# Attention phase software-pipelined by one step: two transposed-probability buffers, two output banks, and the w_out load split in two

A Trainium2 kernel in raw Bass, reviewed for correctness before it was run.

## The reference

~~~python
import jax, jax.numpy as jnp
from jax import lax
import numpy as np
D_MODEL = 1024
BATCH = 1
SEQ = 1024
DEPTH = 1
DEC_BATCH = 1
DEC_SEQ = 256
PAST_LEN = 128
D_MIX = D_MODEL
HEAD_DIM = 64
D_ATTN = D_MIX // 2
N_HEADS = D_ATTN // HEAD_DIM
N_KV_HEADS = 2
Q_PER_KV = N_HEADS // N_KV_HEADS
D_KV = N_KV_HEADS * HEAD_DIM
D_CONV = D_MIX - D_ATTN
CONV_WIDTH = 31
CONV_PAD = CONV_WIDTH // 2
D_IN = D_ATTN + 2 * D_KV + 2 * D_CONV
N_EXPERTS = 16
CAPACITY_FACTOR = 2
D_EXPERT = D_MODEL
GRID_W = 64
ROPE_THETA = 10000.0
ROPE_AXIS_DIM = HEAD_DIM // 2
Q_BLOCK = 128
EPS = 1e-6
kernel_name = "hybrid_conformer_axialgqa_ec_moe_encoder"
def rms_norm(x, g):
    xf = x.astype(jnp.float32)
    y = xf * lax.rsqrt(jnp.mean(xf * xf, axis=-1, keepdims=True) + EPS)
    return (y * g.astype(jnp.float32)).astype(x.dtype)
def layer_norm(x, g, b):
    xf = x.astype(jnp.float32)
    mu = jnp.mean(xf, axis=-1, keepdims=True)
    xc = xf - mu
    y = xc * lax.rsqrt(jnp.mean(xc * xc, axis=-1, keepdims=True) + EPS)
    return (y * g.astype(jnp.float32) + b.astype(jnp.float32)).astype(x.dtype)
def axial_rope_tables(s):
    n_rows = s // GRID_W
    rr, cc = jnp.meshgrid(jnp.arange(n_rows), jnp.arange(GRID_W), indexing='ij')
    row = rr.reshape(-1).astype(jnp.float32)
    col = cc.reshape(-1).astype(jnp.float32)
    inv = ROPE_THETA ** (-jnp.arange(0, ROPE_AXIS_DIM, 2, dtype=jnp.float32) / ROPE_AXIS_DIM)
    ang = jnp.concatenate([row[:, None] * inv, col[:, None] * inv], axis=-1)
    return jnp.cos(ang), jnp.sin(ang)
def apply_rope(x, cos, sin):
    xf = x.astype(jnp.float32)
    x1, x2 = xf[..., 0::2], xf[..., 1::2]
    c, s_ = cos[None, :, None, :], sin[None, :, None, :]
    out = jnp.stack([x1 * c - x2 * s_, x1 * s_ + x2 * c], axis=-1)
    return out.reshape(x.shape).astype(x.dtype)
def blocked_gqa_attention(q, k, v):
    b, s, _, d = q.shape
    nb = s // Q_BLOCK
    qb = q.reshape(b, nb, Q_BLOCK, N_KV_HEADS, Q_PER_KV, d).transpose(1, 0, 2, 3, 4, 5)
    scale = HEAD_DIM ** -0.5
    def one_block(qblk):
        sc = jnp.einsum('bqkgd,bskd->bkgqs', qblk, k).astype(jnp.float32) * scale
        p = jax.nn.softmax(sc, axis=-1)
        return jnp.einsum('bkgqs,bskd->bqkgd', p.astype(v.dtype), v)
    o = lax.map(one_block, qb)
    return o.transpose(1, 0, 2, 3, 4, 5).reshape(b, s, N_HEADS * d)
def conformer_conv(u, conv_w, conv_b, ln_g, ln_b):
    val, gate = jnp.split(u, 2, axis=-1)
    a = val * jax.nn.sigmoid(gate)
    y = lax.conv_general_dilated(a, conv_w, window_strides=(1,), padding=((CONV_PAD, CONV_PAD),),
                                 dimension_numbers=('NWC', 'WIO', 'NWC'), feature_group_count=D_CONV)
    y = layer_norm(y + conv_b, ln_g, ln_b)
    return jax.nn.silu(y)
def expert_choice_ffn(h, w_router, w_gate, w_up, w_down):
    b, s, d = h.shape
    t = h.reshape(-1, d)
    n = t.shape[0]
    cap = CAPACITY_FACTOR * n // N_EXPERTS
    aff = jax.nn.softmax((t @ w_router).astype(jnp.float32), axis=-1)
    g, idx = lax.top_k(aff.T, cap)
    xe = t[idx]
    hid = jax.nn.silu(jnp.einsum('ecd,edf->ecf', xe, w_gate)) * jnp.einsum('ecd,edf->ecf', xe, w_up)
    ye = jnp.einsum('ecf,efd->ecd', hid, w_down) * g[..., None].astype(t.dtype)
    out = jnp.zeros_like(t).at[idx.reshape(-1)].add(ye.reshape(-1, d))
    return out.reshape(b, s, d)
def encoder_layer(x, c, ada_w, ada_b, norm_mix, w_in, q_norm, k_norm, conv_w, conv_b,
                  conv_ln_g, conv_ln_b, w_out, norm_ffn, w_router, w_gate, w_up, w_down):
    b, s, _ = x.shape
    mod = jax.nn.silu(c) @ ada_w + ada_b
    shift1, scale1, gate1, shift2, scale2, gate2 = [m[:, None, :] for m in jnp.split(mod, 6, axis=-1)]
    h = rms_norm(x, norm_mix) * (1 + scale1) + shift1
    z = h @ w_in
    q, k, v, u = jnp.split(z, [D_ATTN, D_ATTN + D_KV, D_ATTN + 2 * D_KV], axis=-1)
    cos, sin = axial_rope_tables(s)
    q = apply_rope(rms_norm(q.reshape(b, s, N_HEADS, HEAD_DIM), q_norm), cos, sin)
    k = apply_rope(rms_norm(k.reshape(b, s, N_KV_HEADS, HEAD_DIM), k_norm), cos, sin)
    v = v.reshape(b, s, N_KV_HEADS, HEAD_DIM)
    attn_out = blocked_gqa_attention(q, k, v)
    conv_out = conformer_conv(u, conv_w, conv_b, conv_ln_g, conv_ln_b)
    mix = jnp.concatenate([attn_out, conv_out], axis=-1) @ w_out
    x = x + gate1 * mix
    h2 = rms_norm(x, norm_ffn) * (1 + scale2) + shift2
    x = x + gate2 * expert_choice_ffn(h2, w_router, w_gate, w_up, w_down)
    return x
def setup_inputs(seed: int = 0) -> dict:
    key = jax.random.key(seed)
    ks = jax.random.split(key, 24)
    f32 = jnp.float32
    nrm = lambda k, shape, sc: jax.random.normal(k, shape, f32) * sc
    D = D_MODEL
    return {
        "x_prompt": nrm(ks[0], (BATCH, SEQ, D), 1.0),
        "x_sample": nrm(ks[1], (DEC_BATCH, DEC_SEQ, D), 1.0),
        "c_prompt": nrm(ks[2], (BATCH, D), 1.0),
        "c_sample": nrm(ks[3], (DEC_BATCH, D), 1.0),
        "ada_w": nrm(ks[4], (DEPTH, D, 6 * D), 0.5 * D ** -0.5),
        "ada_b": nrm(ks[5], (DEPTH, 6 * D), 0.02),
        "norm_mix": 1.0 + nrm(ks[6], (DEPTH, D), 0.05),
        "w_in": nrm(ks[7], (DEPTH, D, D_IN), D ** -0.5),
        "q_norm": 1.0 + nrm(ks[8], (DEPTH, HEAD_DIM), 0.05),
        "k_norm": 1.0 + nrm(ks[9], (DEPTH, HEAD_DIM), 0.05),
        "conv_w": nrm(ks[10], (DEPTH, CONV_WIDTH, 1, D_CONV), CONV_WIDTH ** -0.5),
        "conv_b": nrm(ks[11], (DEPTH, D_CONV), 0.02),
        "conv_ln_g": 1.0 + nrm(ks[12], (DEPTH, D_CONV), 0.05),
        "conv_ln_b": nrm(ks[13], (DEPTH, D_CONV), 0.02),
        "w_out": nrm(ks[14], (DEPTH, D_MIX, D), D_MIX ** -0.5),
        "norm_ffn": 1.0 + nrm(ks[15], (DEPTH, D), 0.05),
        "w_router": nrm(ks[16], (DEPTH, D, N_EXPERTS), D ** -0.5),
        "w_gate": nrm(ks[17], (DEPTH, N_EXPERTS, D, D_EXPERT), D ** -0.5),
        "w_up": nrm(ks[18], (DEPTH, N_EXPERTS, D, D_EXPERT), D ** -0.5),
        "w_down": nrm(ks[19], (DEPTH, N_EXPERTS, D_EXPERT, D), D_EXPERT ** -0.5),
    }
def reference(x_prompt, x_sample, c_prompt, c_sample, ada_w, ada_b, norm_mix, w_in, q_norm, k_norm,
              conv_w, conv_b, conv_ln_g, conv_ln_b, w_out, norm_ffn, w_router, w_gate, w_up, w_down):
    y_prompt = x_prompt
    y_sample = x_sample
    for l in range(DEPTH):
        p = (ada_w[l], ada_b[l], norm_mix[l], w_in[l], q_norm[l], k_norm[l], conv_w[l], conv_b[l],
             conv_ln_g[l], conv_ln_b[l], w_out[l], norm_ffn[l], w_router[l], w_gate[l], w_up[l], w_down[l])
        y_prompt = encoder_layer(y_prompt, c_prompt, *p)
        y_sample = encoder_layer(y_sample, c_sample, *p)
    return (y_prompt, y_sample)
_drawn_inputs = setup_inputs
def setup_inputs(seed=0):
    import zlib
    import numpy as np
    out = dict(_drawn_inputs(seed))
    spreads = {}
    factors = {'ada_b': 3.94,
     'norm_mix': 6.786,
     'q_norm': 8.0,
     'k_norm': 8.0,
     'conv_b': 8.0,
     'conv_ln_g': 7.046,
     'conv_ln_b': 8.0,
     'norm_ffn': 5.212}
    for name, (base, spread) in spreads.items():
        noise = np.random.default_rng([zlib.crc32(name.encode()), seed]).standard_normal(out[name].shape)
        drawn = base * np.exp(spread * noise) if base else spread * noise
        out[name] = __import__('jax').numpy.asarray(drawn.astype(out[name].dtype))
    for name, factor in factors.items():
        out[name] = (out[name] * factor).astype(out[name].dtype)
    return out
~~~

## The kernel before

This version passed the check below.

Parts that the change does not touch are left out, as marked.

~~~python
from contextlib import ExitStack
import numpy as np
import concourse.bass as bass
from concourse import mybir
F32 = mybir.dt.float32
F32R = mybir.dt.float32r
U32 = mybir.dt.uint32
ACT = mybir.ActivationFunctionType
ALU = mybir.AluOpType
AX = mybir.AxisListType
P = 128
D = 1024
KC = D // P
SP_TOK, SS_TOK = 1024, 256
TOK = SP_TOK + SS_TOK
NT = TOK // P
NPAIR = NT // 2
HD = 64
NH = 8
NKV = 2
QPK = NH // NKV
DA = NH * HD
DKV = NKV * HD
DC = D - DA
CC = DC // P
TAPS = 31
PAD = TAPS // 2
D_IN = DA + 2 * DKV + 2 * DC
NQKV = DA + 2 * DKV
NE = 16
CAP_P = 2 * SP_TOK // NE
CAP_S = 2 * SS_TOK // NE
CAP = CAP_P + CAP_S
EPS = 1e-6
LOWEST = -1.0
A_PROMPT = PAD
A_SAMPLE = PAD + SP_TOK + 2 * PAD
A_LEN = A_SAMPLE + SS_TOK + PAD
A_ROW = A_LEN + 4
C_SAMPLE = SP_TOK + 2 * PAD
C_LEN = C_SAMPLE + SS_TOK
TAPS_FIRST = 7
TAPS_STEP = (TAPS - TAPS_FIRST) // (SP_TOK // P)
SHIFT1, SCALE1, GATE1, SHIFT2, SCALE2, GATE2 = (i * KC for i in range(6))
ADA_BLOCK = 512
ADA_FIRST = 2 * D // ADA_BLOCK
ADA_BLOCKS = 6 * D // ADA_BLOCK
ROW_C, ROW_NMIX, ROW_NFFN, ROW_CB, ROW_LG, ROW_LB, ROW_AB = 0, 16, 24, 32, 36, 40, 44
ROWS = ROW_AB + 48
def encoder_layer(nc, x_p, x_s, c_p, c_s, ada_w, ada_b, norm_mix, w_in, q_norm, k_norm, conv_w, conv_b,
                  ln_g, ln_b, w_out, norm_ffn, w_router, w_gate, w_up, w_down, rope_cos, rope_sin,
                  y_p, y_s):
    xn_p = nc.dram_tensor("xn_prompt", (SP_TOK, D), F32).ap()
    xn_s = nc.dram_tensor("xn_sample", (SS_TOK, D), F32).ap()
# ... lines 55 to 108 left out
    k_lo = put("k_lo", [P, NKV, TOK], F32R, Z2 + 51200)
    v_one = put("v_one", [P, NT, NKV, P], F32, Z2 + 61440)
    a_t = put("a_t", [P, CC, A_ROW], F32, Z2 + 71680)
    junk = put("junk", [P, D], F32, Z3 + 4096)
    qk = [put(f"qk{i}", [P, 10, HD], F32, Z3 + 8192 + 2560 * i) for i in range(2)]
    sq = put("sq", [P, 10, HD], F32, Z3 + 13312)
    rot1 = sq
    rot2 = put("rot2", [P, 10, HD], F32, Z3 + 15872)
    sig = put("sig", [P, 2, 2 * P], F32, Z3 + 18432)
    ada2 = [put(f"ada2_{i}", [P, KC, ADA_BLOCK], F32, Z1 + 32768 + 16384 * i) for i in range(3)]
    diag = put("diag", [P, 2, 4, P], F32, Z1 + 32768)
    c_t = put("c_t", [P, CC, C_LEN], F32, Z3)
    w_out_sb = put("w_out_sb", [P, KC, D], F32, Z1)
    probs = put("probs", [P, 2, SP_TOK], F32, Z1 + 32768)
    probs_t = put("probs_t", [P, KC, QPK, P], F32, Z1 + 40960)
    mix_t = put("mix_t", [P, CC, TOK], F32, Z1 + 57344)
    q_now = put("q_now", [P, 2, P], F32R, Z1 + 77824)
    rsum = put("rsum", [HD, QPK, P], F32, Z1 + 78848)
    sq_c = put("sq_c", [P, CC, 512], F32, Z1 + 32768)
    rt_c = put("rt_c", [P, 512], F32, Z1 + 40960)
    rs_c = put("rs_c", [P, 512], F32, Z1 + 43008)
    x_again = put("x_again", [P, 2, D], F32, Z1 + 32768)
    x1 = put("x1", [P, 2, D], F32, Z1 + 40960)
    xn2 = put("xn2", [P, 2, D], F32, Z1 + 49152)
    h2_t = put("h2_t", [P, 2, KC, 2 * P], F32, Z2 + 65536)
    logits_t = put("logits_t", [NE, TOK], F32, Z2 + 81920)
    aff = put("aff", [P, NT, NE], F32, Z3)
# ... lines 136 to 141 left out
    MC = 256
    NS = D // MC
# ... lines 144 to 154 left out
    with ExitStack() as ctx:
        two = [ctx.enter_context(nc.psum_tensor(f"banks{2 * i}", [P, 2, 512], F32)) for i in range(4)]
        def bank(k):
            return two[k // 2][:, k % 2, :]
        def sem(name):
            return ctx.enter_context(nc.semaphore(name))
# ... lines 161 to 165 left out
        wqkv_loaded = sem("wqkv_loaded")
        w_out_loaded = sem("w_out_loaded")
        x_loaded = sem("x_loaded")
        ident_made = sem("ident_made")
# ... lines 170 to 282 left out
        def group(p):
            return 1 if p == NPAIR - 1 else 0
        def x_rows(p):
            src = x_s[0] if group(p) else x_p[0, 2 * P * p:2 * P * (p + 1), :]
            return src.rearrange("(a q) d -> q a d", q=P)
        def a_cols(p):
            return A_SAMPLE if group(p) else A_PROMPT + 2 * P * p
        def attention_phases():
            n = 0
            for j in range(NKV):
                for t0, nt in ((0, SP_TOK // P), (SP_TOK // P, SS_TOK // P)):
                    yield j, t0, nt, n
                    n += nt
        phases = list(attention_phases())
        STEPS = sum(ph[2] for ph in phases)
        HEADS_ALL = STEPS * QPK
        def conv_slices(c, k):
            return a_t[:, c, k:k + C_LEN]
        block = ctx.enter_context(nc.Block())
        @block.sync
        def _(sp):
            for r, src, n in ((ROW_C, c_p[0], KC), (ROW_C + KC, c_s[0], KC), (ROW_NMIX, norm_mix[0], KC),
                              (ROW_NFFN, norm_ffn[0], KC), (ROW_CB, conv_b[0], CC), (ROW_LG, ln_g[0], CC),
                              (ROW_LB, ln_b[0], CC), (ROW_AB, ada_b[0], 6 * KC)):
                sp.dma_start(rows[r:r + n, :], src.rearrange("(k q) -> k q", q=P)).then_inc(rows_loaded, 16)
            sp.dma_start(taps_row[:, :], conv_w[0, :, 0, :]).then_inc(rows_loaded, 16)
            sp.dma_start(x_in[:, :, :], x_rows(0)).then_inc(x_loaded, 16)
            ada_view = ada_w[0].rearrange("(k q) (b n) -> b q k n", q=P, n=ADA_BLOCK)
            for b in range(ADA_FIRST):
# ... lines 312 to 321 left out
            sp.dma_start(w_in_sb[:, :, 0:NQKV], w_view[:, :, 0:NQKV]).then_inc(wqkv_loaded, 16)
            sp.dma_start(router[:, :, :], w_router[0].rearrange("(k q) e -> q k e", q=P)).then_inc(router_loaded, 16)
            for p in range(1, NPAIR):
                n = turn_at["x", p - 1] + 3
                sp.wait_ge(t_ready[n % 2], n // 2 + 1)
                sp.dma_start(x_in[:, :, :], x_rows(p)).then_inc(x_loaded, 16)
            sp.wait_ge(qkv_ready, 2 * NT)
            for b in range(ADA_FIRST, ADA_BLOCKS):
                i = b - ADA_FIRST
                if i >= 3:
                    sp.wait_ge(rows_ready, b - 2)
                sp.dma_start(ada2[i % 3][:, :, :], ada_view[b]).then_inc(ada_loaded[i % 3], 16)
            sp.dma_start(w_out_sb[:, :, :], w_out[0].rearrange("(k q) n -> q k n", q=P)).then_inc(w_out_loaded, 16)
            gate_view = w_gate[0].rearrange("e (k q) (s n) -> e s q k n", q=P, n=MC)
            up_view = w_up[0].rearrange("e (k q) (s n) -> e s q k n", q=P, n=MC)
            down_view = w_down[0].rearrange("e (k q) (s n) -> e s q k n", q=P, n=MC)
            for p in range(NPAIR):
                if p == 0:
                    sp.wait_ge(conv_out, 3 * CC)
                    sp.wait_ge(out_bank_free, STEPS + 1)
                else:
                    sp.wait_ge(x1_ready, 2 * p)
                sp.dma_start(x_again[:, :, :], x_rows(p)).then_inc(x_reloaded, 16)
                if p == 0:
                    for s in range(NS):
                        sp.dma_start(gate_w_sb[:, s], gate_view[0, s]).then_inc(gate_w_loaded[s], 16)
                        sp.dma_start(up_w_sb[:, s], up_view[0, s]).then_inc(up_w_loaded[s], 16)
                for a in range(2):
                    q = 2 * p + a
                    dst_y = y_s[0] if group(p) else y_p[0, 2 * P * p:2 * P * (p + 1)]
                    dst_n = xn_s if group(p) else xn_p[2 * P * p:2 * P * (p + 1)]
                    sp.wait_ge(x1_ready, q + 1)
                    sp.dma_start(dst_y[P * a:P * (a + 1), :], x1[:, a, :]).then_inc(y_stored[a], 16)
# ... lines 355 to 357 left out
            for s in range(NS):
                sp.dma_start(down_w_sb[:, s], down_view[0, s]).then_inc(down_w_loaded[s], 16)
            with sp.Fori(1, NE) as e:
                for s in range(NS):
                    m = 2 * s + 1
# ... lines 363 to 371 left out
        def _(pool):
# ... lines 373 to 380 left out
            pool.memset(a_t[:, :, A_SAMPLE + SS_TOK:A_ROW], 0.0).then_inc(fills_made, 1)
            pool.memset(v_one[:, :, :, HD:P], 1.0).then_inc(fills_made, 1)
            for q in range(NT):
                a = q % 2
# ... lines 385 to 396 left out
                last.then_inc(rot2_ready, 1)
            for n in (n_turns[0] - 2, n_turns[0] - 1):
                pool.wait_ge(t_free[n % 2], n // 2 + 1)
            pool.wait_ge(rows_ready, ADA_BLOCKS)
            def copy_q(n, h, t, head):
                if n is not None:
                    pool.wait_ge(scores_ready, n - 1)
                pool.tensor_copy(q_now[:, h % 2, :], q_st[:, t, head, :]).then_inc(q_copied, 1)
            j0, t0, _, _ = phases[0]
            copy_q(None, 0, t0, j0 * QPK)
            copy_q(None, 1, t0, j0 * QPK + 1)
            for i, (j, t0, nt, s0) in enumerate(phases):
                def ahead(step, t, nxt):
                    n = step * QPK
                    copy_q(n + 2, 2, t, j * QPK + 2)
                    copy_q(n + 3, 3, t, j * QPK + 3)
                    if nxt is not None:
                        nj, ntile = nxt
                        copy_q(n + 4, 0, ntile, nj * QPK)
                        copy_q(n + 5, 1, ntile, nj * QPK + 1)
                with pool.Fori(0, nt - 1) as r:
                    ahead(r + s0, r + t0, (j, r + t0 + 1))
                follow = (phases[i + 1][0], phases[i + 1][1]) if i + 1 < len(phases) else None
                ahead(s0 + nt - 1, t0 + nt - 1, follow)
            for q in range(NT):
                p, a = q // 2, q % 2
                pool.wait_ge(x_reloaded, 16 * (p + 1))
                pool.wait_ge(mix_gated, q + 1)
                pool.tensor_tensor(x1[:, a, :], x1[:, a, :], x_again[:, a, :], ALU.add).then_inc(x1_ready, 1)
            def fetch(e, n):
                pool.tensor_copy(i_now[:, 0:1], i_top_p[:, bass.ds(e, 1)]).then_inc(idx_copied, 1)
                pool.tensor_copy(i_now[0:CAP_S, 1:2], i_top_s[0:CAP_S, bass.ds(e, 1)]).then_inc(idx_copied, 1)
                pool.wait_ge(idx_copied, n)
                pool.sem_inc(pool_steps, 1)
                pool.indirect_dma_start(xg_p[:, :], None, xn_p, bass.IndirectOffsetOnAxis(i_now[:, 0:1], axis=0)).then_inc(gathered, 16)
                pool.indirect_dma_start(xg_s[:, :], None, xn_s, bass.IndirectOffsetOnAxis(i_now[0:CAP_S, 1:2], axis=0)).then_inc(gathered, 16)
            pool.wait_ge(top_ready, 4)
            pool.wait_ge(fills_made, 6)
            for a in range(2):
                pool.wait_ge(xn_stored[a], 16 * NPAIR)
                pool.wait_ge(y_stored[a], 16 * NPAIR)
            pool.sem_inc(ye_free, 1)
            fetch(0, 2)
            def expert(e, more):
# ... lines 441 to 444 left out
                pool.tensor_copy(i_now[0:CAP_S, 3:4], i_top_s[0:CAP_S, bass.ds(e, 1)]).then_inc(idx_copied, 1)
                pool.wait_ge(idx_copied, 4 * e + (6 if more else 4))
                pool.wait_ge(ye_ready, 4 * e + 5)
                pool.sem_inc(pool_steps, 1)
                pool.indirect_dma_start(y_p[0], bass.IndirectOffsetOnAxis(i_now[:, 2:3], axis=0), ye_p[:, :], None,
                                        compute_op=ALU.add).then_inc(scattered, 16)
                pool.indirect_dma_start(y_s[0], bass.IndirectOffsetOnAxis(i_now[0:CAP_S, 3:4], axis=0), ye_s[:, :], None,
                                        compute_op=ALU.add).then_inc(scattered, 16)
                pool.wait_ge(scattered, 32 * e + 32)
                pool.sem_inc(ye_free, 1)
            with pool.Fori(0, NE - 1) as e:
                expert(e, True)
            expert(NE - 1, False)
        @block.scalar
        def _(act):
# ... lines 460 to 488 left out
            def high_out(p, a):
                t = 2 * p + a
                for i in range(3):
                    n = turn_at["q", p, a] + i
                    act.wait_ge(t_ready[n % 2], n // 2 + 1)
                    if i < 2:
                        src = bank(n % 2)[0:HD, :].rearrange("d (h q) -> d h q", h=4)
                        last = act.activation(q_st[0:HD, t, 4 * i:4 * i + 4, :], src, ACT.Copy)
                    else:
                        src = bank(n % 2)[0:HD, 0:NKV * P].rearrange("d (j q) -> d j q", j=NKV)
                        act.activation(k_hi[0:HD, :, P * t:P * (t + 1)], src, ACT.Copy)
                        last = act.activation(k_hi[HD:P, :, P * t:P * (t + 1)], src, ACT.Copy)
                    last.then_inc(high_ready, 1)
            def copies(p, a):
# ... lines 503 to 509 left out
                act.activation(qk[a][:, NH:NH + NKV, :], bank(6 + a)[:, 0:DKV].rearrange("p (h d) -> p h d", h=NKV), ACT.Copy)
                act.activation(v_one[:, q, :, 0:HD], bank(6 + a)[:, DKV:2 * DKV].rearrange("p (h d) -> p h d", h=NKV),
                               ACT.Copy).then_inc(qkv_copied, 1)
                act.wait_ge(sq_summed, q + 1)
# ... lines 514 to 529 left out
                copies(p, 0)
                if p + 1 < NPAIR:
                    x_out(p + 1)
                copies(p, 1)
                high_out(p, 0)
            high_out(NPAIR - 1, 1)
            for b in range(ADA_FIRST, ADA_BLOCKS):
                copy_rows(b)
            for n in range(4):
                act.wait_ge(gate_rows_ready, n + 1)
                act.activation(gate1_row[:, n // 2, 512 * (n % 2):512 * (n % 2) + 512], bank(2 + n % 2), ACT.Copy).then_inc(gate_rows_copied, 1)
            act.sem_inc(turn_bank_free, 2)
            act.sem_inc(out_bank_free, 1)
            def exponent(n, h, nk):
                act.wait_ge(max_ready, n + 1)
                act.activation(probs[:, h % 2, 0:P * nk], two[h % 2][:, :, :].rearrange("p b n -> p (b n)")[:, 0:P * nk], ACT.Exp,
                               bias=negmax[:, h:h + 1]).then_inc(probs_ready, 1)
            def probs_out(n, h, nk):
                for half in range(2):
                    act.wait_ge(turned, 2 * n + half + 1)
                    kk = nk // 2
                    act.activation(probs_t[:, kk * half:kk * half + kk, h, :],
                                   bank(4 + half)[:, 0:kk * P].rearrange("p (k q) -> p k q", k=kk), ACT.Copy).then_inc(turn_bank_free, 1)
            exponent(0, 0, phases[0][2])
            for i, (j, t0, nt, s0) in enumerate(phases):
                def soft(step, nxt_nk):
                    n = step * QPK
                    for h in range(QPK):
                        if h + 1 < QPK:
                            exponent(n + h + 1, h + 1, nt)
                        elif nxt_nk is not None:
                            exponent(n + QPK, 0, nxt_nk)
                        probs_out(n + h, h, nt)
                with act.Fori(0, nt - 1) as r:
                    soft(r + s0, nt)
                soft(s0 + nt - 1, phases[i + 1][2] if i + 1 < len(phases) else None)
            for s, (o, n) in enumerate(((0, 512), (512, 512), (C_SAMPLE, SS_TOK))):
                for c in range(CC):
                    act.wait_ge(centred, CC * s + c + 1)
                    if s and c == 0:
                        act.wait_ge(var_ready, s)
                    act.activation(sq_c[:, c, 0:n], c_t[:, c, o:o + n], ACT.Square).then_inc(squared, 1)
                act.wait_ge(var_ready, s + 1)
                act.activation(rt_c[:, 0:n], bank(1)[:, 0:n], ACT.Sqrt, scale=1.0 / DC, bias=eps_col[:, :]).then_inc(root_ready, 1)
            for s, (o, n) in enumerate(((0, 512), (512, 512), (C_SAMPLE, SS_TOK))):
                for c in range(CC):
                    act.wait_ge(scaled, CC * s + c + 1)
                    act.activation(c_t[:, c, o:o + n], c_t[:, c, o:o + n], ACT.Silu, scale=cols[:, ROW_LG + c:ROW_LG + c + 1],
# ... lines 578 to 608 left out
            act.activation(aff[:, :, :], aff[:, :, :], ACT.Exp).then_inc(router_exp, 1)
            def y_out(e, half):
                act.wait_ge(y_turned, 2 * e + half + 1)
                act.sem_inc(act_steps, 1)
                act.activation(ye_p[:, 512 * half:512 * half + 512], bank(6), ACT.Copy,
                               scale=g_top_p[:, bass.ds(e, 1)]).then_inc(ye_ready, 1)
                act.activation(ye_s[:, 512 * half:512 * half + 512], bank(7)[0:CAP_S, :], ACT.Copy,
                               scale=g_top_s[0:CAP_S, bass.ds(e, 1)]).then_inc(ye_ready, 1)
            act.wait_ge(top_ready, 4)
            act.sem_inc(ye_ready, 1)
            with act.Fori(0, NE) as e:
                for m in range(KC):
                    act.wait_ge(gate_ready, e * KC + m + 1)
# ... lines 622 to 626 left out
        def _(pe):
# ... lines 628 to 715 left out
            for b in range(ADA_FIRST, ADA_BLOCKS):
                i = b - ADA_FIRST
                prior = 2 if i % 3 == 0 else 1
                mod_block(b, ada2[i % 3], (i % 3, prior + i // 3 + 1))
                if i:
# ... lines 721 to 723 left out
            for n in range(4):
# ... lines 725 to 727 left out
                for i in range(4):
                    last = pe.matmul(bank(2 + n % 2)[:, P * i:P * (i + 1)], ones[:, :], diag[:, n % 2, i, :], start=True, stop=True)
                last.then_inc(gate_rows_ready, 1)
            pe.wait_ge(gate_rows_copied, 4)
            last_turn = n_turns[0] - 1
            for n in (last_turn - 1, last_turn):
                pe.wait_ge(t_free[n % 2], n // 2 + 1)
            def scores(n, h, j, t0, nk, first=False):
                pe.wait_ge(q_copied, n + 1)
                if not first:
                    pe.wait_ge(probs_ready, n - 1)
                k0 = P * t0
                for c in range(0, P * nk, 512):
                    w = min(512, P * nk - c)
                    for part, ks in enumerate((k_hi, k_lo)):
                        last = pe.matmul(two[h % 2][:, c // 512, 0:w], q_now[:, h % 2, :], ks[:, j, k0 + c:k0 + c + w],
                                         start=(part == 0), stop=(part == 1))
                last.then_inc(scores_ready, 1)
            def turn_probs(n, h, nk):
                pe.wait_ge(probs_ready, n + 1)
                kk = nk // 2
                for half in range(2):
                    pe.wait_ge(turn_bank_free, 2 * n + half + 1)
                    for k in range(kk):
                        last = pe.transpose(bank(4 + half)[:, P * k:P * (k + 1)],
                                            probs[:, h % 2, P * (kk * half + k):P * (kk * half + k + 1)], ident[:, :])
                    last.then_inc(turned, 1)
            def weigh(step, j, t0, nk):
                pe.wait_ge(turn_bank_free, step * 8 + 10)
                pe.wait_ge(out_bank_free, step + 1)
                for k in range(nk):
                    last = pe.matmul(bank(6), v_one[:, t0 + k, j, :], probs_t[:, k, :, :].rearrange("p h q -> p (h q)"),
                                     start=(k == 0), stop=(k == nk - 1))
                last.then_inc(pv_ready, 1)
            j0, t00, nt0, _ = phases[0]
            scores(0, 0, j0, t00, nt0, first=True)
            scores(1, 1, j0, t00, nt0, first=True)
            for i, (j, t0, nt, s0) in enumerate(phases):
                def attend(step, nxt):
                    n = step * QPK
                    turn_probs(n, 0, nt)
                    scores(n + 2, 2, j, t0, nt)
                    turn_probs(n + 1, 1, nt)
                    scores(n + 3, 3, j, t0, nt)
                    turn_probs(n + 2, 2, nt)
                    if nxt is not None:
                        scores(n + 4, 0, *nxt)
                    turn_probs(n + 3, 3, nt)
                    if nxt is not None:
                        scores(n + 5, 1, *nxt)
                    weigh(step, j, t0, nt)
                with pe.Fori(0, nt - 1) as r:
                    attend(r + s0, (j, t0, nt))
                attend(s0 + nt - 1, (phases[i + 1][0], phases[i + 1][1], phases[i + 1][2]) if i + 1 < len(phases) else None)
            pe.wait_ge(probs_ready, HEADS_ALL)
            for c in range(CC):
                pe.wait_ge(conv_done[c], TAPS)
            for s, (o, n) in enumerate(((0, 512), (512, 512), (C_SAMPLE, SS_TOK))):
                if s:
                    pe.wait_ge(centred, CC * s)
                for c in range(CC):
                    last = pe.matmul(bank(0)[:, 0:n], ones[:, :], c_t[:, c, o:o + n], start=(c == 0), stop=(c == CC - 1))
                last.then_inc(mean_ready, 1)
                pe.wait_ge(squared, CC * (s + 1))
                if s:
                    pe.wait_ge(root_ready, s)
# ... lines 794 to 796 left out
            def project_out(q):
                if q >= 2:
                    pe.wait_ge(mix_gated, q - 1)
                p = q // 2
                o = C_SAMPLE + P * (q % 2) if group(p) else P * q
                for half in range(2):
                    for k in range(KC):
                        lhs = mix_t[:, k, P * q:P * (q + 1)] if k < CC else c_t[:, k - CC, o:o + P]
                        last = pe.matmul(two[q % 2][:, half, :], lhs, w_out_sb[:, k, 512 * half:512 * half + 512],
                                         start=(k == 0), stop=(k == KC - 1))
                last.then_inc(mix_ready, 1)
# ... lines 808 to 814 left out
                        for a in range(2):
                            last = pe.transpose(bank(4 + n % 2)[:, 256 * c + P * a:256 * c + P * (a + 1)],
                                                xn2[:, a, P * (2 * i + c):P * (2 * i + c + 1)], ident[:, :])
                    last.then_inc(t2_ready[n % 2], 1)
            def route(p):
                for b in range(2):
                    pe.wait_ge(t2_free[b], 2 * p + 2)
                if p:
                    pe.wait_ge(logits_copied, p)
                for k in range(KC):
                    last = pe.matmul(bank(6)[0:NE, 0:2 * P], router[:, k, :], h2_t[:, p % 2, k, :], start=(k == 0), stop=(k == KC - 1))
                last.then_inc(logits_ready, 1)
            pe.wait_ge(w_out_loaded, 16)
            pe.wait_ge(root_ready, 3)
            pe.wait_ge(conv_out, 3 * CC)
            pe.wait_ge(out_bank_free, STEPS + 1)
            pe.wait_ge(router_loaded, 16)
            for p in range(NPAIR):
                project_out(2 * p)
                if p:
                    turn_x1(p - 1)
                project_out(2 * p + 1)
                if p:
                    route(p - 1)
            turn_x1(NPAIR - 1)
            route(NPAIR - 1)
            pe.wait_ge(logits_copied, NPAIR)
            pe.wait_ge(mix_gated, NT)
# ... lines 843 to 869 left out
            def columns(b, w, m, x, ready, n):
                for k in range(KC):
                    if ready is not None:
                        pe.wait_ge(ready, n + k + 1)
                    last = pe.matmul(bank(b)[:, 0:CAP], w[:, m // 2, k, P * (m % 2):P * (m % 2) + P], x[:, k, :],
                                     start=(k == 0), stop=(k == KC - 1))
                return last
            def expert(e, more):
                pe.wait_ge(x_scaled, KC * e + KC)
                for m in range(KC):
                    pe.wait_ge(hid_ready, KC * e + m + 1)
                    if m % 2 == 0:
                        pe.wait_ge(gate_w_loaded[m // 2], 16 * e + 16)
                    columns(m % 2, gate_w_sb, m, xe_t, None, 0).then_inc(gate_ready, 1)
                    if m % 2 == 0:
                        pe.wait_ge(up_w_loaded[m // 2], 16 * e + 16)
                    columns(2 + m % 2, up_w_sb, m, xe_t, None, 0).then_inc(up_ready, 1)
                for m in range(KC):
                    pe.wait_ge(y_scaled, KC * e + m + 1)
                    if m % 2 == 0:
                        pe.wait_ge(down_w_loaded[m // 2], 16 * e + 16)
                    columns(4 + m % 2, down_w_sb, m, hid, hid_ready if m == 0 else None, KC * e + 2).then_inc(down_ready, 1)
                    if more:
                        if m == 0:
# ... lines 894 to 910 left out
        def _(dve):
# ... lines 912 to 914 left out
            dve.wait_ge(gains_loaded, 64)
            dve.tensor_scalar(gains[:, 0, :], gains[:, 0, :], HD ** -0.5, None, ALU.mult).then_inc(gains_scaled, 1)
            dve.wait_ge(gains_scaled, 1)
            dve.tensor_scalar(ngains[:, :, :], gains[:, :, :], -1.0, None, ALU.mult).then_inc(gains_scaled, 1)
            dve.wait_ge(gains_scaled, 2)
            for g in range(2):
# ... lines 921 to 930 left out
            def norm_x(p):
                dve.wait_ge(x_root, p + 1)
                dve.reciprocal(rs_x[:, :], rt_x[:, :]).then_inc(x_recip, 1)
                dve.wait_ge(x_recip, p + 1)
                for a in range(2):
                    dve.tensor_scalar(x_in[:, a, :], x_in[:, a, :], rs_x[:, a:a + 1], None, ALU.mult).then_inc(x_normed, 1)
            norm_x(0)
            dve.wait_ge(rows_turned, ADA_FIRST)
# ... lines 939 to 961 left out
            def low_out(p, a):
                t = 2 * p + a
                for i in range(3):
                    n = turn_at["q", p, a] + i
                    dve.wait_ge(high_ready, 3 * t + i + 1)
                    if i < 2:
                        src = bank(n % 2)[0:HD, :].rearrange("d (h q) -> d h q", h=4)
                        last = dve.tensor_tensor(q_st[HD:P, t, 4 * i:4 * i + 4, :], src,
                                                 q_st[0:HD, t, 4 * i:4 * i + 4, :].bitcast(F32), ALU.subtract)
                    else:
                        src = bank(n % 2)[0:HD, 0:NKV * P].rearrange("d (j q) -> d j q", j=NKV)
                        for lo in (0, HD):
# ... lines 974 to 976 left out
            def qk_norm(q):
# ... lines 978 to 980 left out
                dve.wait_ge(q_root, q + 1)
                dve.reciprocal(rs_q[:, a, :], rt_q[:, a, :]).then_inc(q_recip, 1)
                dve.wait_ge(q_recip, q + 1)
                dve.tensor_tensor(qk[a][:, :, :], qk[a][:, :, :], rs_q[:, a, :].unsqueeze(2).to_broadcast([P, 10, HD]),
# ... lines 985 to 1010 left out
            dve.wait_ge(fills_made, 6)
            def tap(c, k, n):
                dve.wait_ge(conv_done[c], n)
                dve.scalar_tensor_tensor(out=c_t[:, c, :], in0=a_t[:, c, bass.ds(k, C_LEN)], scalar=taps[:, c, bass.ds(k, 1)],
# ... lines 1015 to 1018 left out
            for c in range(CC):
                dve.tensor_scalar(c_t[:, c, :], conv_slices(c, 0), taps[:, c, 0:1], cols[:, ROW_CB + c:ROW_CB + c + 1],
                                  ALU.mult, ALU.add).then_inc(conv_done[c], 1)
            for k in range(1, TAPS_FIRST):
                for c in range(CC):
                    tap(c, k, k)
            dve.wait_ge(rows_turned, ADA_BLOCKS)
            mod_cols(GATE1, 6 * KC)
            dve.wait_ge(mod_ready, 2)
            scale_of(a2, ROW_NFFN, SCALE2)
            for n in range(4):
                if n >= 2:
                    dve.wait_ge(gate_rows_ready, n - 1)
                for i in range(4):
                    k = GATE1 + 4 * (n % 2) + i
                    dve.tensor_scalar(diag[:, n % 2, i, :], ident[:, :], mod[:, k, n // 2:n // 2 + 1], None, ALU.mult).then_inc(diag_ready, 1)
            def maximum(n, h, nk):
                dve.wait_ge(scores_ready, n + 1)
                dve.tensor_reduce(negmax[:, h:h + 1], two[h % 2][:, :, :].rearrange("p b n -> p (b n)")[:, 0:P * nk], AX.X,
                                  ALU.max, negate=True).then_inc(max_ready, 1)
            def divide(step, t, j):
                dve.wait_ge(pv_ready, step + 1)
                dve.reciprocal(rsum[:, :, :].rearrange("d h q -> d (h q)"), bank(6)[HD:P, :]).then_inc(sums_inverted, 1)
                dve.wait_ge(sums_inverted, step + 1)
                o = bank(6)[0:HD, :].rearrange("d (c b q) -> d c b q", c=2, b=2)
                r = rsum[:, :, :].rearrange("d (c b) q -> d c b q", b=2)
                for b in range(2):
                    last = dve.tensor_tensor(mix_t[HD * b:HD * (b + 1), 2 * j:2 * j + 2, bass.ds(t * P, P)], o[:, :, b, :], r[:, :, b, :], ALU.mult)
                last.then_inc(out_bank_free, 1)
            maximum(0, 0, phases[0][2])
            maximum(1, 1, phases[0][2])
            for i, (j, t0, nt, s0) in enumerate(phases):
                chunks = (2 * j, 2 * j + 1) if t0 == 0 else ()
                def between(step, t, r, nxt_nk):
                    n = step * QPK
                    def some(i):
                        for c in chunks:
                            tap(c, r * TAPS_STEP + (TAPS_FIRST + i), r * TAPS_STEP + (TAPS_FIRST + i))
                    maximum(n + 2, 2, nt)
                    some(0)
                    maximum(n + 3, 3, nt)
                    some(1)
                    if nxt_nk is not None:
                        maximum(n + 4, 0, nxt_nk)
                        maximum(n + 5, 1, nxt_nk)
                    some(2)
                    divide(step, t, j)
                with dve.Fori(0, nt - 1) as r:
                    between(r + s0, r + t0, r, nt)
                between(s0 + nt - 1, t0 + nt - 1, nt - 1, phases[i + 1][2] if i + 1 < len(phases) else None)
            for s, (o, n) in enumerate(((0, 512), (512, 512), (C_SAMPLE, SS_TOK))):
                dve.wait_ge(mean_ready, s + 1)
                for c in range(CC):
                    dve.scalar_tensor_tensor(out=c_t[:, c, o:o + n], in0=bank(0)[:, 0:n], scalar=-1.0 / DC, in1=c_t[:, c, o:o + n],
                                             op0=ALU.mult, op1=ALU.add).then_inc(centred, 1)
                dve.wait_ge(root_ready, s + 1)
                dve.reciprocal(rs_c[:, 0:n], rt_c[:, 0:n]).then_inc(inv_ready, 1)
                dve.wait_ge(inv_ready, s + 1)
                dve.wait_ge(squared, CC * (s + 1))
                for c in range(CC):
                    dve.tensor_tensor(c_t[:, c, o:o + n], c_t[:, c, o:o + n], rs_c[:, 0:n], ALU.mult).then_inc(scaled, 1)
            def gate_mix(q):
# ... lines 1081 to 1087 left out
            def norm_x1(q):
                a = q % 2
                dve.wait_ge(x1_root, q + 1)
                dve.reciprocal(rs_x[:, 0:1], rt_x[:, 0:1]).then_inc(x1_recip, 1)
                dve.wait_ge(x1_recip, q + 1)
                dve.tensor_scalar(xn2[:, a, :], x1[:, a, :], rs_x[:, 0:1], None, ALU.mult).then_inc(xn2_ready, 1)
            def h2_out(p):
                g = group(p)
# ... lines 1096 to 1123 left out
            dve.wait_ge(router_sum, 1)
            dve.reciprocal(smx[:, 2, :], smx[:, 1, :]).then_inc(router_inv, 1)
            dve.wait_ge(router_inv, 1)
            dve.tensor_tensor(aff[:, :, :], aff[:, :, :], smx[:, 2, :].unsqueeze(2).to_broadcast([P, NT, NE]), ALU.mult).then_inc(aff_ready, 1)
# ... lines 1128 to 1132 left out
            dve.wait_ge(aff_copied, 3)
            def top_eight(vals, top, idx, r, step):
                if r:
                    dve.wait_ge(step, 3 * r)
                dve.max(top[:, 0, 8 * r:8 * r + 8], vals[:, :]).then_inc(step, 1)
                dve.wait_ge(step, 3 * r + 1)
                dve.max_index(idx[:, 8 * r:8 * r + 8], top[:, 0, 8 * r:8 * r + 8], vals[:, :]).then_inc(step, 1)
                dve.wait_ge(step, 3 * r + 2)
                dve.match_replace(vals[:, :], top[:, 0, 8 * r:8 * r + 8], vals[:, :], LOWEST).then_inc(step, 1)
            for r in range(CAP_P // 8):
                top_eight(aff_p, top_p, idx_p, r, top_p_step)
# ... lines 1144 to 1160 left out
            def expert(e, more):
# ... lines 1162 to 1165 left out
                for m in range(KC):
                    dve.wait_ge(down_ready, KC * e + m + 1)
                    b = bank(4 + m % 2)
                    dve.tensor_scalar(y_t[:, m, 0:CAP_P], b[:, 0:CAP_P], mod[:, GATE2 + m, 0:1], None, ALU.mult)
                    dve.tensor_scalar(y_t[:, m, CAP_P:CAP], b[:, CAP_P:CAP], mod[:, GATE2 + m, 1:2], None, ALU.mult).then_inc(y_scaled, 1)
                    if more:
                        token_out(e + 1, m)
# ... lines 1173 to 1186 left out
_INS = ["x_prompt", "x_sample", "c_prompt", "c_sample", "ada_w", "ada_b", "norm_mix", "w_in", "q_norm", "k_norm",
        "conv_w", "conv_b", "conv_ln_g", "conv_ln_b", "w_out", "norm_ffn", "w_router", "w_gate", "w_up", "w_down"]
def kernel(**inputs):
# ... lines 1190 to 1196 left out
    for name, a in arrays.items():
        args.append(nc.dram_tensor(name, a.shape, mybir.dt.from_np(a.dtype), kind="ExternalInput").ap())
    for name, shape in (("out_prompt", (1, SP_TOK, D)), ("out_sample", (1, SS_TOK, D))):
        args.append(nc.dram_tensor(name, shape, F32, kind="ExternalOutput").ap())
# ... lines 1201 to 1204 left out
~~~

## The change

The attention loop should stop stalling TensorE between the last transposed probabilities of a query tile and its product with V. The product of step s-1 is cut into four parts that run between the transposes and score matmuls of step s. `probs_t` and the output PSUM bank alternate by step parity, and the loops are unrolled by two so that parity is static. The second `probs_t` borrows the first half of `w_out_sb`, so that half of `w_out` is loaded only after the last product.

~~~diff
--- before.py
+++ after.py
@@ -119,9 +119,9 @@
     diag = put("diag", [P, 2, 4, P], F32, Z1 + 32768)
     c_t = put("c_t", [P, CC, C_LEN], F32, Z3)
     w_out_sb = put("w_out_sb", [P, KC, D], F32, Z1)
     probs = put("probs", [P, 2, SP_TOK], F32, Z1 + 32768)
-    probs_t = put("probs_t", [P, KC, QPK, P], F32, Z1 + 40960)
+    probs_t = [put(f"probs_t{i}", [P, KC, QPK, P], F32, o) for i, o in enumerate((Z1 + 40960, Z1))]
     mix_t = put("mix_t", [P, CC, TOK], F32, Z1 + 57344)
     q_now = put("q_now", [P, 2, P], F32R, Z1 + 77824)
     rsum = put("rsum", [HD, QPK, P], F32, Z1 + 78848)
     sq_c = put("sq_c", [P, CC, 512], F32, Z1 + 32768)
@@ -295,8 +295,15 @@
                     n += nt
         phases = list(attention_phases())
         STEPS = sum(ph[2] for ph in phases)
         HEADS_ALL = STEPS * QPK
+        def steps_of(eng, nt, one):
+            one(0, 0, True, False)
+            if nt > 2:
+                with eng.Fori(0, nt // 2 - 1) as r:
+                    one(2 * r + 1, 1, False, False)
+                    one(2 * r + 2, 0, False, False)
+            one(nt - 1, 1, False, True)
         def conv_slices(c, k):
             return a_t[:, c, k:k + C_LEN]
         block = ctx.enter_context(nc.Block())
         @block.sync
@@ -330,16 +337,19 @@
                 i = b - ADA_FIRST
                 if i >= 3:
                     sp.wait_ge(rows_ready, b - 2)
                 sp.dma_start(ada2[i % 3][:, :, :], ada_view[b]).then_inc(ada_loaded[i % 3], 16)
-            sp.dma_start(w_out_sb[:, :, :], w_out[0].rearrange("(k q) n -> q k n", q=P)).then_inc(w_out_loaded, 16)
+            w_out_view = w_out[0].rearrange("(k q) n -> q k n", q=P)
+            sp.dma_start(w_out_sb[:, CC:, :], w_out_view[:, CC:, :]).then_inc(w_out_loaded, 16)
+            sp.wait_ge(pv_ready, STEPS + 2)
+            sp.dma_start(w_out_sb[:, 0:CC, :], w_out_view[:, 0:CC, :]).then_inc(w_out_loaded, 16)
             gate_view = w_gate[0].rearrange("e (k q) (s n) -> e s q k n", q=P, n=MC)
             up_view = w_up[0].rearrange("e (k q) (s n) -> e s q k n", q=P, n=MC)
             down_view = w_down[0].rearrange("e (k q) (s n) -> e s q k n", q=P, n=MC)
             for p in range(NPAIR):
                 if p == 0:
                     sp.wait_ge(conv_out, 3 * CC)
-                    sp.wait_ge(out_bank_free, STEPS + 1)
+                    sp.wait_ge(out_bank_free, STEPS + 2)
                 else:
                     sp.wait_ge(x1_ready, 2 * p)
                 sp.dma_start(x_again[:, :, :], x_rows(p)).then_inc(x_reloaded, 16)
                 if p == 0:
@@ -405,20 +415,19 @@
             j0, t0, _, _ = phases[0]
             copy_q(None, 0, t0, j0 * QPK)
             copy_q(None, 1, t0, j0 * QPK + 1)
             for i, (j, t0, nt, s0) in enumerate(phases):
-                def ahead(step, t, nxt):
-                    n = step * QPK
-                    copy_q(n + 2, 2, t, j * QPK + 2)
-                    copy_q(n + 3, 3, t, j * QPK + 3)
+                follow = (phases[i + 1][0], phases[i + 1][1]) if i + 1 < len(phases) else None
+                def ahead(l, parity, first, last):
+                    n = (l + s0) * QPK
+                    copy_q(n + 2, 2, l + t0, j * QPK + 2)
+                    copy_q(n + 3, 3, l + t0, j * QPK + 3)
+                    nxt = follow if last else (j, l + (t0 + 1))
                     if nxt is not None:
-                        nj, ntile = nxt
-                        copy_q(n + 4, 0, ntile, nj * QPK)
-                        copy_q(n + 5, 1, ntile, nj * QPK + 1)
-                with pool.Fori(0, nt - 1) as r:
-                    ahead(r + s0, r + t0, (j, r + t0 + 1))
-                follow = (phases[i + 1][0], phases[i + 1][1]) if i + 1 < len(phases) else None
-                ahead(s0 + nt - 1, t0 + nt - 1, follow)
+                        nj, tile = nxt
+                        copy_q(n + 4, 0, tile, nj * QPK)
+                        copy_q(n + 5, 1, tile, nj * QPK + 1)
+                steps_of(pool, nt, ahead)
             for q in range(NT):
                 p, a = q // 2, q % 2
                 pool.wait_ge(x_reloaded, 16 * (p + 1))
                 pool.wait_ge(mix_gated, q + 1)
@@ -538,32 +547,33 @@
             for n in range(4):
                 act.wait_ge(gate_rows_ready, n + 1)
                 act.activation(gate1_row[:, n // 2, 512 * (n % 2):512 * (n % 2) + 512], bank(2 + n % 2), ACT.Copy).then_inc(gate_rows_copied, 1)
             act.sem_inc(turn_bank_free, 2)
-            act.sem_inc(out_bank_free, 1)
+            act.sem_inc(out_bank_free, 2)
             def exponent(n, h, nk):
                 act.wait_ge(max_ready, n + 1)
                 act.activation(probs[:, h % 2, 0:P * nk], two[h % 2][:, :, :].rearrange("p b n -> p (b n)")[:, 0:P * nk], ACT.Exp,
                                bias=negmax[:, h:h + 1]).then_inc(probs_ready, 1)
-            def probs_out(n, h, nk):
+            def probs_out(n, h, nk, parity):
                 for half in range(2):
                     act.wait_ge(turned, 2 * n + half + 1)
                     kk = nk // 2
-                    act.activation(probs_t[:, kk * half:kk * half + kk, h, :],
+                    act.activation(probs_t[parity][:, kk * half:kk * half + kk, h, :],
                                    bank(4 + half)[:, 0:kk * P].rearrange("p (k q) -> p k q", k=kk), ACT.Copy).then_inc(turn_bank_free, 1)
             exponent(0, 0, phases[0][2])
             for i, (j, t0, nt, s0) in enumerate(phases):
-                def soft(step, nxt_nk):
-                    n = step * QPK
+                def soft(l, parity, first, last):
+                    n = (l + s0) * QPK
+                    nxt_nk = nt if not last else phases[i + 1][2] if i + 1 < len(phases) else None
                     for h in range(QPK):
                         if h + 1 < QPK:
                             exponent(n + h + 1, h + 1, nt)
                         elif nxt_nk is not None:
                             exponent(n + QPK, 0, nxt_nk)
-                        probs_out(n + h, h, nt)
-                with act.Fori(0, nt - 1) as r:
-                    soft(r + s0, nt)
-                soft(s0 + nt - 1, phases[i + 1][2] if i + 1 < len(phases) else None)
+                        if h == 0:
+                            act.wait_ge(pv_ready, l + (s0 + 1))
+                        probs_out(n + h, h, nt, parity)
+                steps_of(act, nt, soft)
             for s, (o, n) in enumerate(((0, 512), (512, 512), (C_SAMPLE, SS_TOK))):
                 for c in range(CC):
                     act.wait_ge(centred, CC * s + c + 1)
                     if s and c == 0:
@@ -751,35 +761,37 @@
                     for k in range(kk):
                         last = pe.transpose(bank(4 + half)[:, P * k:P * (k + 1)],
                                             probs[:, h % 2, P * (kk * half + k):P * (kk * half + k + 1)], ident[:, :])
                     last.then_inc(turned, 1)
-            def weigh(step, j, t0, nk):
-                pe.wait_ge(turn_bank_free, step * 8 + 10)
-                pe.wait_ge(out_bank_free, step + 1)
-                for k in range(nk):
-                    last = pe.matmul(bank(6), v_one[:, t0 + k, j, :], probs_t[:, k, :, :].rearrange("p h q -> p (h q)"),
+            def weigh(step, parity, j, t0, nk, part):
+                if part == 0:
+                    pe.wait_ge(turn_bank_free, step * 8 + 10)
+                    pe.wait_ge(out_bank_free, step + 1)
+                for k in range(nk * part // QPK, nk * (part + 1) // QPK):
+                    last = pe.matmul(bank(6 + parity), v_one[:, t0 + k, j, :], probs_t[parity][:, k, :, :].rearrange("p h q -> p (h q)"),
                                      start=(k == 0), stop=(k == nk - 1))
-                last.then_inc(pv_ready, 1)
+                if part == QPK - 1:
+                    last.then_inc(pv_ready, 1)
             j0, t00, nt0, _ = phases[0]
+            pe.sem_inc(pv_ready, 2)
             scores(0, 0, j0, t00, nt0, first=True)
             scores(1, 1, j0, t00, nt0, first=True)
             for i, (j, t0, nt, s0) in enumerate(phases):
-                def attend(step, nxt):
-                    n = step * QPK
-                    turn_probs(n, 0, nt)
-                    scores(n + 2, 2, j, t0, nt)
-                    turn_probs(n + 1, 1, nt)
-                    scores(n + 3, 3, j, t0, nt)
-                    turn_probs(n + 2, 2, nt)
-                    if nxt is not None:
-                        scores(n + 4, 0, *nxt)
-                    turn_probs(n + 3, 3, nt)
-                    if nxt is not None:
-                        scores(n + 5, 1, *nxt)
-                    weigh(step, j, t0, nt)
-                with pe.Fori(0, nt - 1) as r:
-                    attend(r + s0, (j, t0, nt))
-                attend(s0 + nt - 1, (phases[i + 1][0], phases[i + 1][1], phases[i + 1][2]) if i + 1 < len(phases) else None)
+                def attend(l, parity, first, last):
+                    n = (l + s0) * QPK
+                    ahead = (j, t0, nt) if not last else phases[i + 1][0:3] if i + 1 < len(phases) else None
+                    behind = (j, t0, nt) if not first else phases[i - 1][0:3] if i else None
+                    for h in range(QPK):
+                        turn_probs(n + h, h, nt)
+                        if h < 2:
+                            scores(n + h + 2, h + 2, j, t0, nt)
+                        elif ahead is not None:
+                            scores(n + h + 2, h - 2, *ahead)
+                        if behind is not None:
+                            weigh(l + (s0 - 1), 1 - parity, *behind, h)
+                steps_of(pe, nt, attend)
+            for part in range(QPK):
+                weigh(STEPS - 1, 1, *phases[-1][0:3], part)
             pe.wait_ge(probs_ready, HEADS_ALL)
             for c in range(CC):
                 pe.wait_ge(conv_done[c], TAPS)
             for s, (o, n) in enumerate(((0, 512), (512, 512), (C_SAMPLE, SS_TOK))):
@@ -823,12 +835,12 @@
                     pe.wait_ge(logits_copied, p)
                 for k in range(KC):
                     last = pe.matmul(bank(6)[0:NE, 0:2 * P], router[:, k, :], h2_t[:, p % 2, k, :], start=(k == 0), stop=(k == KC - 1))
                 last.then_inc(logits_ready, 1)
-            pe.wait_ge(w_out_loaded, 16)
+            pe.wait_ge(w_out_loaded, 32)
             pe.wait_ge(root_ready, 3)
             pe.wait_ge(conv_out, 3 * CC)
-            pe.wait_ge(out_bank_free, STEPS + 1)
+            pe.wait_ge(out_bank_free, STEPS + 2)
             pe.wait_ge(router_loaded, 16)
             for p in range(NPAIR):
                 project_out(2 * p)
                 if p:
@@ -1035,38 +1047,45 @@
             def maximum(n, h, nk):
                 dve.wait_ge(scores_ready, n + 1)
                 dve.tensor_reduce(negmax[:, h:h + 1], two[h % 2][:, :, :].rearrange("p b n -> p (b n)")[:, 0:P * nk], AX.X,
                                   ALU.max, negate=True).then_inc(max_ready, 1)
-            def divide(step, t, j):
-                dve.wait_ge(pv_ready, step + 1)
-                dve.reciprocal(rsum[:, :, :].rearrange("d h q -> d (h q)"), bank(6)[HD:P, :]).then_inc(sums_inverted, 1)
+            def divide(step, parity, t, j):
+                dve.wait_ge(pv_ready, step + 3)
+                dve.reciprocal(rsum[:, :, :].rearrange("d h q -> d (h q)"), bank(6 + parity)[HD:P, :]).then_inc(sums_inverted, 1)
                 dve.wait_ge(sums_inverted, step + 1)
-                o = bank(6)[0:HD, :].rearrange("d (c b q) -> d c b q", c=2, b=2)
+                o = bank(6 + parity)[0:HD, :].rearrange("d (c b q) -> d c b q", c=2, b=2)
                 r = rsum[:, :, :].rearrange("d (c b) q -> d c b q", b=2)
                 for b in range(2):
                     last = dve.tensor_tensor(mix_t[HD * b:HD * (b + 1), 2 * j:2 * j + 2, bass.ds(t * P, P)], o[:, :, b, :], r[:, :, b, :], ALU.mult)
                 last.then_inc(out_bank_free, 1)
             maximum(0, 0, phases[0][2])
             maximum(1, 1, phases[0][2])
             for i, (j, t0, nt, s0) in enumerate(phases):
                 chunks = (2 * j, 2 * j + 1) if t0 == 0 else ()
-                def between(step, t, r, nxt_nk):
-                    n = step * QPK
+                def between(l, parity, first, last):
+                    n = (l + s0) * QPK
+                    nxt_nk = nt if not last else phases[i + 1][2] if i + 1 < len(phases) else None
                     def some(i):
                         for c in chunks:
-                            tap(c, r * TAPS_STEP + (TAPS_FIRST + i), r * TAPS_STEP + (TAPS_FIRST + i))
+                            k = l * TAPS_STEP + (TAPS_FIRST + i)
+                            tap(c, k, k)
                     maximum(n + 2, 2, nt)
                     some(0)
                     maximum(n + 3, 3, nt)
                     some(1)
                     if nxt_nk is not None:
                         maximum(n + 4, 0, nxt_nk)
+                        some(2)
                         maximum(n + 5, 1, nxt_nk)
-                    some(2)
-                    divide(step, t, j)
-                with dve.Fori(0, nt - 1) as r:
-                    between(r + s0, r + t0, r, nt)
-                between(s0 + nt - 1, t0 + nt - 1, nt - 1, phases[i + 1][2] if i + 1 < len(phases) else None)
+                    else:
+                        some(2)
+                    if not first:
+                        divide(l + (s0 - 1), 1 - parity, l + (t0 - 1), j)
+                    elif i:
+                        pj, pt0, pnt, _ = phases[i - 1]
+                        divide(s0 - 1, 1 - parity, pt0 + pnt - 1, pj)
+                steps_of(dve, nt, between)
+            divide(STEPS - 1, 1, phases[-1][1] + phases[-1][2] - 1, phases[-1][0])
             for s, (o, n) in enumerate(((0, 512), (512, 512), (C_SAMPLE, SS_TOK))):
                 dve.wait_ge(mean_ready, s + 1)
                 for c in range(CC):
                     dve.scalar_tensor_tensor(out=c_t[:, c, o:o + n], in0=bank(0)[:, 0:n], scalar=-1.0 / DC, in1=c_t[:, c, o:o + n],
~~~

## The check

The check is the build for the chip, then a run in the instruction-level simulator with its race detector on. The run must end, and the outputs must be finite and agree with the reference within bounds. The ways it can end:

A. it passes
B. a data race: two accesses to the same memory (SBUF, PSUM or DRAM) that nothing orders, a PSUM bank conflict among them
C. a semaphore race: a wait that different increments can meet, or an increment or clear that is not ordered with a wait and can change what the wait sees
D. deadlock or hang: instructions wait on each other for ever, whether the build finds the cycle, the simulator stops, or the run times out
E. NaN or inf turns up in an output or on the way
F. wrong values: finite, but they differ from the reference by more than the check allows
G. a read of memory that was never written or still holds another tile's data, or an access out of bounds
H. the build refuses the kernel: no space, an operand or instruction that the hardware rules do not allow, or a check of the builder such as low-precision accumulation
I. the chip stops the program with an error

## The review, before the run

**Loop cover and parity.** `steps_of` runs local step 0, then `2r+1` and `2r+2` for r in 0..nt//2-2, then `nt-1`. For nt=8 that is 0, 1..6, 7; for nt=2 it is 0, 1. Phases start at s0 = 0, 8, 10, 18, all even, so local parity equals global parity. The closing `weigh(STEPS - 1, 1, ...)` is step 19, which is odd. Safe.

**Parts of the product.** `range(nk * part // QPK, nk * (part + 1) // QPK)` gives two k per part for nk=8. For nk=2 it gives none, k=0, none, k=1. Part 3 always holds k=nk-1, so `last` is bound and `stop` is set. Scores and transposes between the parts use banks 0-5, so no `start` clears the open group.

**`probs_t[parity]`.** ACT writes it and PE reads it in `weigh`.
- Before overwriting at step s, ACT waits `pv_ready` at s+1. The count starts at 2, so this means `weigh(s-2)` is done.
- `weigh(s)` waits `turn_bank_free` at 8s+10, which is 2 plus 8(s+1).

**Banks 6 and 7.** ACT now gives `out_bank_free` 2.
- `weigh(s)` waits for s+1, so `divide(s-2)` is done and the bank of that parity is free.
- `divide(s)` waits `pv_ready` at s+3, so `weigh(s)` is complete.
- Earlier users of bank 7 are ordered: PE has waited on `gate_rows_copied` from ACT and consumed the DVE diagonals.
- The final waits of `STEPS + 2` equal 2+20, all divides.

**Z1 overlay.** `probs_t[1]` takes 16384 bytes at Z1, exactly `w_out_sb[:, 0:CC]`. The early DMA fills only `CC:`. The late one waits `pv_ready` at 22, the last product. PE then waits `w_out_loaded` at 32. The old contents of Z1 were already dead before the old `w_out` load, and ACT is past the same PE work.

**Deadlock.**
- In step s PE needs only `divide(s-3)` for `weigh(s-1)`.
- DVE reaches `divide(s-1)` after `maximum(n+5)`, whose scores PE issues before part 3.
- ACT's new wait needs `weigh(s-2)`, finished at the end of PE step s-1, which needs nothing later from ACT.
- The tail has no cycle.

**Pool and taps.** `copy_q` keeps its numbering and its tile `l + (t0 + 1)`. Tap indices 3l+7+i still run 7..30, and `some(2)` moves only relative to a maximum.

**Semaphores.** `pv_ready` is incremented only by PE. On `out_bank_free`, ACT's increment precedes DVE's first through `weigh(0)`. No wait is ambiguous.

**Least trusted: `rsum`.** It is still a single buffer, and both its writer (`reciprocal`) and its readers (the two multiplies) are on DVE.
- Before the change, each divide waited for a product that had itself waited for the previous divide. Now `weigh(s)` waits only for `divide(s-2)`.
- Inside the loops a chain remains. `divide(s)` waits for a product behind `turn_probs`, hence behind an exponent and a `maximum` that DVE issued after `divide(s-1)`.
- At the tail it is gone. `divide(18)` is followed directly by `divide(19)`, and `pv_ready` 22 depends only on `maximum(79)` and `divide(17)`, both before `divide(18)`.
- The new reciprocal may therefore overwrite `rsum` with only DVE program order behind the old reads.
- This is a write after read on an in-order engine. The Trainium skill's VectorE page reports stale data for same-engine read-after-write, not for this direction.
- If the detector demands a semaphore even here, it reports a race. `top_eight` does wait on exactly such a hazard before `match_replace`, which may be only caution.

**Other.** Dynamic expressions such as `2 * r + 1` use forms the kernel already builds. The unrolled bodies need more register values, a small build risk. Arithmetic is unchanged.

A 57%, B 28%, C 2%, D 4%, E 1%, F 2%, G 1%, H 4%, I 1%

Forecast: A

## The result

The version failed with a data race.

~~~text
RaceCondition: Single-core race (core 0)
WRITE(rsum_110) without proper synchronization with prior op READ(rsum_110) which is DVE instruction #447, but this WRITE is only synchronized with DVE instructions through #446.
Prior Instruction I-5829 : DVE TensorTensor wait:S[sums_inverted]>=19 out=[dt.float32@mix_t_108_set+3584:[[5120, 64], [1280, 2], [1, 128]]] in=[dt.float32@banks6_set:[[1024, 64], [256, 2], [1, 128]], dt.float32@rsum_110_set:[[512, 64], [256, 2], [1, 128]]] op=AluOpType.mult 
Current Instruction I-5832 : DVE Reciprocal wait:S[pv_ready]>=22 out=[dt.float32@rsum_110_set:[[512, 64], [1, 512]]] in=[dt.float32@banks6_set+66048:[[1024, 64], [1, 512]]]  update:S[sums_inverted]++1
~~~

## The repair

A later version passed the same check. Against the failing version:

~~~diff
--- before.py
+++ after.py
@@ -1044,18 +1044,19 @@
                 for i in range(4):
                     k = GATE1 + 4 * (n % 2) + i
                     dve.tensor_scalar(diag[:, n % 2, i, :], ident[:, :], mod[:, k, n // 2:n // 2 + 1], None, ALU.mult).then_inc(diag_ready, 1)
             def maximum(n, h, nk):
                 dve.wait_ge(scores_ready, n + 1)
                 dve.tensor_reduce(negmax[:, h:h + 1], two[h % 2][:, :, :].rearrange("p b n -> p (b n)")[:, 0:P * nk], AX.X,
                                   ALU.max, negate=True).then_inc(max_ready, 1)
             def divide(step, parity, t, j):
                 dve.wait_ge(pv_ready, step + 3)
+                dve.wait_ge(out_bank_free, step + 2)
                 dve.reciprocal(rsum[:, :, :].rearrange("d h q -> d (h q)"), bank(6 + parity)[HD:P, :]).then_inc(sums_inverted, 1)
                 dve.wait_ge(sums_inverted, step + 1)
                 o = bank(6 + parity)[0:HD, :].rearrange("d (c b q) -> d c b q", c=2, b=2)
                 r = rsum[:, :, :].rearrange("d (c b) q -> d c b q", b=2)
                 for b in range(2):
                     last = dve.tensor_tensor(mix_t[HD * b:HD * (b + 1), 2 * j:2 * j + 2, bass.ds(t * P, P)], o[:, :, b, :], r[:, :, b, :], ALU.mult)
                 last.then_inc(out_bank_free, 1)
             maximum(0, 0, phases[0][2])
             maximum(1, 1, phases[0][2])
~~~

## Why

**Which instructions.** The message can be tied to loop steps by counting.

The earlier instruction waits on `sums_inverted` at 19. In `divide` that wait is `step + 1`, so it belongs to step 18. Its output starts at 3584 in `mix_t`. For j=1, t=8 the offset is 2·1280 + 8·128 = 3584, which is step 18's tile. It starts at partition 0, so it is the b=0 multiply.

The later instruction waits on `pv_ready` at 22, which is `step + 3` for step 19. Its input is at `banks6_set+66048` = 64·1024 + 512, which is bank 7 from partition 64. It is the `reciprocal` of the closing call `divide(STEPS - 1, 1, ...)`.

**The fault.** `rsum` is one buffer. Every `divide` writes it with `reciprocal` and then reads it with two multiplies.

Before the change, ACT gave `out_bank_free` 1, and `weigh(s)` waited for `step + 1`. That needed all divides through s-1. `divide(s)` then waited for that product, so the wait on `pv_ready` also covered the last reads of `rsum`.

The change raised ACT's credit to 2 and alternates banks 6 and 7. `weigh(s)` now needs only divides through s-2. Nothing replaced the lost order for `rsum`.

**Why only the tail.** At the earlier steps another chain remains. The product that `divide(s)` waits for lies behind `turn_probs(4s+7)`. That lies behind an exponent and `maximum(4s+7)`, which DVE issues after `divide(s-1)`.

At step 19 DVE issues `maximum(78)`, `maximum(79)`, `divide(18)`, and then the closing `divide(19)`. The last `weigh` depends on `maximum(79)` and on `out_bank_free` at 20, which is 2 + 18 and so reaches `divide(17)`. Neither shows that the multiplies of `divide(18)` have finished.

DVE's own wait on `sums_inverted` at 19 covers the reciprocal of step 18. That fits "only synchronized with DVE instructions through #446", although the message does not print #446. The multiply #447 is uncovered.

**The repair.** One line does it: `dve.wait_ge(out_bank_free, step + 2)` before the reciprocal. The counter holds 2 from ACT plus one per finished divide, so `step + 2` means that divides 0 to step-1 have finished. For step 19 it is 21, which includes the b=1 multiply of step 18. The b=0 multiply precedes that one on DVE, and the check accepts this as covering it.

For step 0 the wait is 2, which ACT alone supplies. The other increments come from earlier DVE instructions, so the wait adds no cycle.

It is a real ordering between the reads and the overwrite. The repaired version changes nothing else and passes. The rest of the change, namely `steps_of`, the two `probs_t` buffers, the split `w_out` load and the four-part `weigh`, therefore needed no correction to pass, although moving each product and divide one step later is what puts `divide(18)` and `divide(19)` next to each other on DVE.

**Not settled.** By the chain above the wait is needed only at the closing call. A wait there alone, or two `rsum` buffers alternating by parity, should also satisfy the check (not run).

## On a chip

Probably only the checker objects. By the hold model on the Trainium skill's VectorE page, an instruction whose first PSUM input starts in another quadrant than the last PSUM read starts only after every earlier Vector instruction has finished; here the multiplies read bank 6 from partition 0 and the reciprocal reads bank 7 from partition 64. That page says no vendor document describes the model, and nothing shown ran this pair on a chip.

## The review in hindsight

The review named the cause and chose another letter. It picked out `rsum`, saw that `weigh(s)` now waits only for `divide(s-2)`, showed that the loop chain ends at the tail, and wrote that "`divide(18)` is followed directly by `divide(19)`". That is the reported pair.

The step that went wrong is the weight given to "This is a write after read on an in-order engine." The sentence is true, but a pass needed the race detector to grant program order within one engine. The review took support from the VectorE page's measurements being of the other direction. The forecast, however, was about the check, and the review's own next bullet made the result hang on what the detector demands.

The code bore on that question. In `top_eight`, `dve.wait_ge(step, 3 * r + 2)` stands between `max_index`, which reads `vals`, and `match_replace`, which overwrites it. The result of `max` is already covered by the wait at `3 * r + 1`, so the second wait serves a same-engine write after read. The review saw this and set it aside as "may be only caution".

The version before the change also ordered every reuse of `rsum` through `pv_ready`. Its pass was therefore no evidence that an unordered reuse is accepted.

## What to carry to other kernels

When a pipeline change gives one resource a second copy and loosens its semaphore by one step, list every other buffer that the old wait protected in passing, and check each one that still has a single copy. Check the epilogue separately: order that the loop body supplies through other work can be missing between the last two calls. Here the check reported an overwrite that follows a read on the same engine, DVE, with no semaphore ordering the two, so program order alone does not close such a suspicion.
